# A change to a kernel

A Trainium2 kernel in raw Bass. Each change is traced through the code before it is run; then its result is given, and at the end why.

## The inputs

From the reference program:

~~~python
D_MODEL = 1024
BATCH = 1
SEQ = 256
DEPTH = 2
CHUNK = 64
HEAD_DIM = 64
D_POOL = D_MODEL // 4
POOL_WINDOWS = (2, 4, 8, 16)
N_POOL_GROUPS = len(POOL_WINDOWS)
POOL_GROUP = D_POOL // N_POOL_GROUPS
D_CHUNK = 3 * D_MODEL // 8
N_CHUNK_HEADS = D_CHUNK // HEAD_DIM
LEFT_CHUNKS = 8
BAND = (LEFT_CHUNKS + 1) * CHUNK
REL_CLIP = 128
D_SB = D_MODEL - D_POOL - D_CHUNK
N_SB_HEADS = D_SB // HEAD_DIM
SB_BLOCK = 128
D_IN = D_POOL + 3 * D_CHUNK + 3 * D_SB
D_FF = ((8 * D_MODEL // 3 + 127) // 128) * 128
N_EXPERTS = 8
TOP_K = 2
D_FF_EXPERT = D_FF
N_DENSE = (DEPTH + 1) // 2
N_MOE = DEPTH // 2
ALPHA = (2.0 * DEPTH) ** 0.25
BETA = (8.0 * DEPTH) ** -0.25
LN_EPS = 1e-5
RMS_EPS = 1e-6
NEG_INF = -1e30
GRID_W = 64
BLOCK = 128
NA_HEADS = 8
NA_ROW_K = 8
NA_COL_K = 16
SW_Q_HEADS = 8
SW_KV_HEADS = 2
SW_WINDOW = 128
DIFF_HEADS = 4
N_BRANCH = 3
BRANCH_W = 512
D_FF_2 = 2816
ROPE_THETA = 10000.0
EPS = 1e-6
NEG = -1e30
A_W = NA_HEADS * HEAD_DIM
B_QW = SW_Q_HEADS * HEAD_DIM
def setup_inputs(seed=0):
    out = dict(first_inputs(seed))
    for name, value in second_inputs(seed + 1).items():
        if name != "x":
            out[name + "_2"] = value
    return out
def setup_inputs(seed=0):
    import zlib
    import numpy as np
    out = dict(_drawn_inputs(seed))
    spreads = {}
    factors = {'pool_scale': 3.155, 'sw_sink_2': 8.0, 'diff_lambda_k1_2': 4.998, 'ffn2_post_g_2': 2.706}
    for name, (base, spread) in spreads.items():
        noise = np.random.default_rng([zlib.crc32(name.encode()), seed]).standard_normal(out[name].shape)
        drawn = base * np.exp(spread * noise) if base else spread * noise
        out[name] = __import__('jax').numpy.asarray(drawn.astype(out[name].dtype))
    for name, factor in factors.items():
        out[name] = (out[name] * factor).astype(out[name].dtype)
    return out
~~~

## The kernel

This version passes the check below. Parts that the changes do not touch are left out, as marked.

~~~python
import math
from contextlib import ExitStack
import numpy as np
import concourse.bass as bass
from concourse import mybir
F32 = mybir.dt.float32
F32R = mybir.dt.float32r
BF16 = mybir.dt.bfloat16
ALU = mybir.AluOpType
ACT = mybir.ActivationFunctionType
AX_X = mybir.AxisListType.X
P = 128
D = 1024
S = 256
TT = S // P
KD = D // P
HD = 64
N_LAYERS = 2
FF = 2816
FCH = 256
N_FCH = FF // FCH
N_EXPERTS = 8
CHUNK_HEADS = 6
SB_HEADS = 6
NA_HEADS = 8
# ... lines 26 to 30 left out
D_IN = 2560
REL_CLIP = 128
NA_ROWS = 4
GRID_W = 64
# ... lines 35 to 38 left out
SCALE = 1.0 / math.sqrt(HD)
POOL_WINDOWS = (2, 4, 8, 16)
QA, KA, VA, QB, KB, QC, KC, VC, GL = 0, 512, 1024, 1536, 2048, 2304, 2816, 3328, 3840
# ... lines 42 to 65 left out
class Chunk:
    def __init__(self, half, rest):
        self.half, self.rest = half, rest
    def at(self, base):
        return self.half * 2 + (self.rest + base)
    def turns(self, first):
        return self.half + (self.rest // 2 + first)
    def next(self, n=1):
        return Chunk(self.half, self.rest + n)
# ... lines 75 to 77 left out
def program(nc, a, out):
    with ExitStack() as ctx:
        def sb(name, shape, dt=F32):
            return ctx.enter_context(nc.sbuf_tensor(name, shape, dt))
        def sem(name):
            return ctx.enter_context(nc.semaphore(name))
        raw_a = sb("raw_a", [P, 2, 4096])
# ... lines 85 to 99 left out
        sc = sb("sc", [P, 2, TT, S])
        pT = sb("pT", [P, 2, TT, S])
        bias = sb("bias", [P, 2, TT, S])
        mask = sb("mask", [P, TT, S])
# ... lines 104 to 134 left out
        zcol = stat[:, 144:145]
        acc = ctx.enter_context(nc.psum_tensor("acc", [P, 4, 512], F32))
# ... lines 137 to 142 stand in the diff
        s_xin = sem("s_xin")
        s_al = [sem("s_al0"), sem("s_al1")]
        s_bl = sem("s_bl")
        s_ahi = sem("s_ahi")
        s_alo = sem("s_alo")
        s_aused = sem("s_aused")
# ... lines 149 to 151 left out
        s_pp = sem("s_pp")
        s_ppa = sem("s_ppa")
        s_ppv = sem("s_ppv")
        s_acc = sem("s_acc")
# ... lines 156 to 169 left out
        s_pool = sem("s_pool")
# ... lines 171 to 178 stand in the diff
        s_pv = sem("s_pv")
        s_o = sem("s_o")
        s_biasl = [sem("s_biasl0"), sem("s_biasl1")]
        s_bias = sem("s_bias")
# ... lines 183 to 188 stand in the diff
        s_plb = sem("s_plb")
# ... lines 190 to 212 left out
        GAINS = gain_rows()
        block = ctx.enter_context(nc.Block())
        def wide(w, cols, n=512):
            return w.rearrange("(k p) n -> p k n", p=P)[:, :, cols:cols + n]
        def ffn_walk(eng, experts, a_side, b_side, head, tail, final=False):
            head()
            if experts == 1:
                turns = (N_FCH - 1) // 2 - final
                with eng.Fori(0, turns) as i:
                    for r in range(2):
                        both(a_side, b_side, Chunk(i, r), 0, i * 2 + (r + 1), 0, i * 2 + r)
                if final:
                    for r in range(2):
                        both(a_side, b_side, Chunk(turns, r), 0, turns * 2 + r + 1, 0, turns * 2 + r)
                tail(Chunk((N_FCH - 1) // 2, 0), 0, N_FCH - 1)
                return
            def pair(ep, last):
                base = ep * N_FCH
                with eng.Fori(0, (N_FCH - 1) // 2) as i:
                    for r in range(2):
                        both(a_side, b_side, Chunk(i + base, r), ep * 2, i * 2 + (r + 1), ep * 2, i * 2 + r)
                both(a_side, b_side, Chunk(base + 5, 0), ep * 2 + 1, 0, ep * 2, N_FCH - 1)
                with eng.Fori(0, (N_FCH - 1) // 2) as i:
                    for r in range(2):
                        both(a_side, b_side, Chunk(i + base + 5, 1 + r), ep * 2 + 1, i * 2 + (r + 1),
                             ep * 2 + 1, i * 2 + r)
                if not last:
                    both(a_side, b_side, Chunk(base + 10, 1), ep * 2 + 2, 0, ep * 2 + 1, N_FCH - 1)
            with eng.Fori(0, experts // 2 - 1) as ep:
                pair(ep, False)
            pair(experts // 2 - 1, True)
            tail(Chunk((experts // 2) * N_FCH - 1, 1), experts - 1, N_FCH - 1)
# ... lines 245 to 248 left out
        def _(sp):
            n = Tally()
            sp.dma_start(x[:, :, :], a["x"][0].rearrange("(t p) d -> p t d", p=P)).then_inc(s_xin, 16)
            n["b"] = 1
            def weight(src, k, cols):
                slot = n["a"] % 2
                if n["a"] >= 2:
                    sp.wait_ge(s_alo, n["a"] - 1)
                dst = raw_a[:, slot, 0:k * cols].rearrange("p (k n) -> p k n", k=k)
                for j in range(2):
# ... lines 259 to 296 stand in the diff
                        weight(wide(w, GL + 1024 * br + 512 * j), KD, 512)
# ... lines 298 to 304 stand in the diff
        @block.tensor
        def _(pe):
# ... lines 307 to 376 left out
                def gate_up(c, e, j):
                    slot = (a0 + c.rest) % 2
                    pe.wait_ge(s_alo, c.at(a0 + 1))
                    if c.rest == 0:
                        wait_pp()
                    else:
                        pe.wait_ge(s_ppv, c.half * 4 + (2 * c.rest + ppv0))
                    wh = hi_a[:, slot, :].rearrange("p (g k n) -> p g k n", g=2, k=KD)
                    wl = lo_a[:, slot, :].rearrange("p (g k n) -> p g k n", g=2, k=KD)
                    for tt in range(TT):
                        for k in range(KD):
                            ts = slice(tt * P, (tt + 1) * P)
                            mm = split3(pp[:, tt, :], uT_hi[:, k, ts], uT_lo[:, k, ts], wh[:, :, k, :],
                                        wl[:, :, k, :], k == 0, k == KD - 1)
                        mm.then_inc(s_pp, 1)
# ... lines 392 to 414 left out
                def side_b(c, e, j):
                    down(c, False)
                    turn(c.next())
# ... lines 418 to 430 left out
            def attention(kind, q0, k0, v0, maps):
# ... lines 432 to 452 left out
                def pt(it):
                    I = i0 + it
                    if I >= 2:
                        pe.wait_ge(s_pte, I - 1)
                    if kind == "diff":
# ... lines 458 to 464 stand in the diff
                            mm = nc.tensor.transpose(acc[:, 2 + I % 2, kt * S + tt * P:kt * S + (tt + 1) * P],
                                                     w[:, tt, kt * P:(kt + 1) * P], ident[:, :])
                    mm.then_inc(s_pt, 1)
                def pv(it):
                    I = i0 + it
# ... lines 470 to 503 left out
                pv(items - 1)
                n["map"] += maps
# ... lines 506 to 511 stand in the diff
                if n["acc"]:
                    pe.wait_ge(s_accfree, n["acc"])
# ... lines 514 to 560 left out
            for l in range(N_LAYERS):
# ... lines 562 to 582 left out
                ffn(1, l + 1 == N_LAYERS)
        @block.scalar
# ... lines 585 to 598 stand in the diff
                for g in range(groups):
                    n["g"] += 1
                    act.wait_ge(s_tps, n["g"])
# ... lines 602 to 633 stand in the diff
                        act.wait_ge(s_pp, c.half * 4 + (2 * c.rest + tt + 1 + pp0))
                        nc.scalar.activation(rows[:, tt, 0:FCH], pp[:, tt, 0:FCH], ACT.Silu).then_inc(s_ppa, 1)
                def down_side(c):
                    act.wait_ge(s_tps, c.at(g0 + 1))
                    nc.scalar.activation(hT_hi[:, 0:2, :].rearrange("p k s -> p (k s)"), tp[:, (g0 + c.rest) % 2, :],
                                         ACT.Copy).then_inc(s_thi, 1)
                    act.wait_ge(s_bl, c.half * 32 + 16 * (c.rest + b0))
# ... lines 641 to 657 stand in the diff
                n["g"] += k
                n["pp"] += 2 * k
            def squares(srcs, final=None):
                for k, (src, col, b) in enumerate(srcs):
# ... lines 662 to 669 left out
                    nc.scalar.activation(scratch, src, ACT.Square, bias=b, accum_out=ss[:, col:col + 1]) \
                      .then_inc(s_ss, 1)
# ... lines 672 to 678 stand in the diff
                                                accum_out=psums[:, M % 4, tt:tt + 1])
                if kind == "sw":
                    h = m // 2 + 4 * (m % 2)
# ... lines 682 to 701 stand in the diff
                n["m0"], n["i0"] = n["map"], n["item"]
                def pair():
# ... lines 704 to 706 left out
                      .then_inc(s_qkT, 1)
# ... lines 708 to 715 stand in the diff
                    I = n["i0"] + it
# ... lines 717 to 737 left out
                act.wait_ge(s_nmean, n["nmean"])
# ... lines 739 to 744 stand in the diff
            for i in range(N_LAYERS):
# ... lines 746 to 751 left out
# ... lines 752 to 762 stand in the diff
                    n["pp"] += 2
                ffn(N_EXPERTS if i == 1 else 1)
# ... lines 765 to 768 left out
            for l in range(N_LAYERS):
# ... lines 770 to 782 left out
                nc.scalar.activation(lam_e[:, :], lam_s[:, :], ACT.Exp).then_inc(s_lame, 1)
                pre()
                for br, (kind, cols) in enumerate((("na", ((0, 512), (512, 512), (1024, 512))),
                                                   ("sw", ((0, 512), (512, 256))),
                                                   ("diff", ((0, 512), (512, 512), (1024, 512))))):
                    for c0, width in cols:
# ... lines 789 to 808 stand in the diff
        def _(dve):
            n = Tally()
            def link(ins):
                n["dve"] += 1
                ins.then_inc(s_dve, 1)
                dve.wait_ge(s_dve, n["dve"])
            def signal(s):
                dve.sem_inc(s, 1)
            def lo_chunk_a():
                slot = n["a"] % 2
                n["a"] += 1
                dve.wait_ge(s_ahi, n["a"])
                nc.vector.tensor_tensor(lo_a[:, slot, :], raw_a[:, slot, :], hi_a[:, slot, :].bitcast(F32),
                                        ALU.subtract).then_inc(s_alo, 1)
            def lo_groups(hi, lo, groups):
                for g in range(groups):
# ... lines 825 to 827 left out
                    nc.vector.tensor_tensor(lo[:, 2 * g:2 * g + 2, :].rearrange("p k s -> p (k s)"),
                                            tp[:, (n["g"] - 1) % 2, :],
# ... lines 830 to 839 stand in the diff
# ... lines 840 to 844 left out
# ... lines 845 to 851 stand in the diff
                    nc.vector.tensor_tensor(lo_a[:, slot, :], raw_a[:, slot, :], hi_a[:, slot, :].bitcast(F32),
                                            ALU.subtract).then_inc(s_alo, 1)
                def hidden(c, e):
                    for tt in range(TT):
                        dve.wait_ge(s_ppa, c.half * 4 + (2 * c.rest + tt + 1 + ppa0))
                        o, s, u = rows[:, tt, FCH:2 * FCH], rows[:, tt, 0:FCH], pp[:, tt, FCH:2 * FCH]
                        if experts == 1:
                            ins = nc.vector.tensor_tensor(o, s, u, ALU.mult)
                        else:
                            ins = nc.vector.scalar_tensor_tensor(out=o, in0=s, scalar=gates[:, tt, bass.ds(e, 1)],
                                                                 in1=u, op0=ALU.mult, op1=ALU.mult)
                        ins.then_inc(s_ppv, 1)
                def down_side(c):
                    dve.wait_ge(s_thi, c.at(hi0 + 1))
                    nc.vector.tensor_tensor(hT_lo[:, 0:2, :].rearrange("p k s -> p (k s)"), tp[:, (g0 + c.rest) % 2, :],
                                            hT_hi[:, 0:2, :].rearrange("p k s -> p (k s)").bitcast(F32),
                                            ALU.subtract).then_inc(s_tlo, 1)
                    dve.wait_ge(s_bhi, c.at(b0 + 1))
# ... lines 870 to 881 stand in the diff
# ... lines 882 to 886 left out
            def layer_norm():
                n["acc"] += 1
                dve.wait_ge(s_acc, n["acc"])
# ... lines 890 to 906 left out
            def rows_ready():
                signal(s_rows)
            def attention(kind, maps, dst, width):
# ... lines 910 to 913 left out
                def scores(m):
# ... lines 915 to 924 left out
                    else:
                        add = mask[:, :, :]
                    if kind == "diff":
                        ins = nc.vector.tensor_scalar(s_o_, s_in, SCALE, None, ALU.mult)
                    else:
                        ins = nc.vector.scalar_tensor_tensor(out=s_o_, in0=s_in, scalar=SCALE, in1=add, op0=ALU.mult,
                                                             op1=ALU.add)
                    link(ins)
                    signal(s_sc)
# ... lines 934 to 948 stand in the diff
                        link(nc.vector.tensor_reduce(negmax[:, M % 4, :], s_o_, AX_X, ALU.max, negate=True))
                        nc.vector.tensor_scalar(negmax[:, M % 4, :], negmax[:, M % 4, :], nsink[:, h:h + 1], None,
                                                ALU.min).then_inc(s_nm, 1)
# ... lines 952 to 960 stand in the diff
                        link(nc.vector.reciprocal(rsum[:, (M + k) % 4, :], psums[:, (M + k) % 4, :]))
                    link(nc.vector.tensor_scalar(rsum[:, (M + 1) % 4, :], rsum[:, (M + 1) % 4, :], nlam, None,
# ... lines 963 to 971 left out
                def output(it):
                    I, M = i0 + it, m0 + it
# ... lines 974 to 983 left out
                    else:
# ... lines 985 to 988 left out
                        ins = nc.vector.tensor_tensor(o, src, rsum[:, M % 4, :].unsqueeze(2).to_broadcast([P, TT, vw]),
                                                      ALU.mult)
                    ins.then_inc(s_o, 1)
                if not biased and kind != "diff":
                    n["maskl"] += 1
                    dve.wait_ge(s_mask, 16 * mask_index[kind][n["layer"]])
                for m in range(per):
# ... lines 996 to 1001 stand in the diff
                            scores(per * (it + 1) + m)
                        if kind == "diff":
# ... lines 1004 to 1010 stand in the diff
# ... lines 1011 to 1013 left out
            def rotate(width, regroup):
                heads = width // HD
# ... lines 1016 to 1043 left out
            signal(s_rows)
# ... lines 1045 to 1050 stand in the diff
                n["layer"] = i
# ... lines 1052 to 1071 left out
                for tt in range(TT):
                    for k, (c0, c1) in enumerate(((0, 256), (256, 640), (640, 1024))):
                        link(nc.vector.scalar_tensor_tensor(out=t[:, tt, c0:c1], in0=t[:, tt, c0:c1],
                                                            scalar=rstd[:, tt * 3 + k:tt * 3 + k + 1],
                                                            in1=vec[:, slot, c0:c1], op0=ALU.mult, op1=ALU.mult))
                signal(s_vecused)
# ... lines 1078 to 1087 stand in the diff
                    for tt in range(TT):
# ... lines 1089 to 1117 left out
            for l in range(N_LAYERS):
# ... lines 1119 to 1158 left out
                for br, (kind, cols) in enumerate((("na", ((0, 512), (512, 512), (1024, 512))),
# ... lines 1160 to 1185 left out
                        signal(s_vecused)
# ... lines 1187 to 1193 stand in the diff
                            ins = nc.vector.tensor_tensor(rows[:, tt, 1536 + 512 * j:2048 + 512 * j], pp[:, tt, :],
# ... lines 1195 to 1197 left out
                        signal(s_merge)
# ... lines 1199 to 1207 stand in the diff
                    for tt in range(TT):
                        gate = rows[:, tt, 1536:2560].rearrange("p (h c) -> p h c", h=2)
                        o = (merged if br == 0 else t)[:, tt, :].rearrange("p (h c) -> p h c", h=2)
                        link(nc.vector.tensor_tensor(o, gate, acc[:, 2 * tt:2 * tt + 2, :], ALU.mult))
# ... lines 1212 to 1223 stand in the diff
        def _(g):
            n = Tally()
            def link(ins):
                n["pool"] += 1
                ins.then_inc(s_pool, 1)
                g.wait_ge(s_pool, n["pool"])
# ... lines 1230 to 1248 left out
            def load_mask(which):
                if n["maskused"]:
# ... lines 1251 to 1257 stand in the diff
                        g.wait_ge(s_biasused, n["bl"] - 1)
                    load(h, n["bl"] % 2)
                    n["bl"] += 1
                start(0)
                for h in range(heads):
# ... lines 1263 to 1272 stand in the diff
                g.wait_ge(s_sum, n["sum"])
                nc.gpsimd.tensor_scalar(nmean, sm, -1.0 / D, None, ALU.mult).then_inc(s_nmean, 1)
# ... lines 1275 to 1280 stand in the diff
            g.dma_start(rt[:, :].rearrange("p (k e) -> p k e", k=KD),
# ... lines 1282 to 1297 left out
            for i in range(N_LAYERS):
                g.dma_start(pool_w[:, :, :], a["pool_w"][i].rearrange("g c d -> c g d")).then_inc(s_pw, 16)
                load_mask(0)
# ... lines 1301 to 1307 stand in the diff
                n["maskused"] += 1
# ... lines 1309 to 1313 left out
            for l in range(N_LAYERS):
                rms(2, [(0, 2, D, RMS_EPS)])
                load_gain()
# ... lines 1317 to 1336 stand in the diff
                n["sum"] += 1
# ... lines 1338 to 1368 left out
~~~

## The check

Each version is built for the chip and then run in the instruction-level simulator with its race detector on. The run must end, and the outputs must be finite and agree with the reference within bounds. A version can fail by a data race, a semaphore race, a deadlock, NaN or inf, wrong values, a read of memory that it has not written, or a refusal by the build. The simulator fills memory that was never written with NaN and refuses most reads of bytes that still belong to an earlier tile.

## Change 1, to the kernel above

~~~diff
--- before.py
+++ after.py
@@ -137,6 +137,7 @@
         pp = ctx.enter_context(nc.psum_tensor("pp", [P, TT, 512], F32))
         tp = ctx.enter_context(nc.psum_tensor("tp", [P, 2, 512], F32))
         ext1 = nc.dram_tensor("chunk_bias_rows", [12, 511], F32, kind="Internal").ap()
+        na_bias = nc.dram_tensor("na_bias", [NA_HEADS, S, S], F32, kind="Internal").ap()
         ext2 = nc.dram_tensor("na_bias_rows", [112, 127], F32, kind="Internal").ap()
         s_const = sem("s_const")
         s_zero = sem("s_zero")
@@ -171,8 +172,9 @@
         s_qk = sem("s_qk")
         s_sc = sem("s_sc")
         s_nm = sem("s_nm")
-        s_ln = sem("s_ln")
+        s_keep = sem("s_keep")
         s_exp = sem("s_exp")
+        s_sbw = sem("s_sbw")
         s_comb = sem("s_comb")
         s_pt = sem("s_pt")
         s_pte = sem("s_pte")
@@ -183,6 +185,8 @@
         s_biasused = sem("s_biasused")
         s_mask = sem("s_mask")
         s_maskused = sem("s_maskused")
+        s_nbld = [sem("s_nbld0"), sem("s_nbld1")]
+        s_nbst = [sem("s_nbst0"), sem("s_nbst1")]
         s_ext = sem("s_ext")
         s_pw = sem("s_pw")
         s_pla = sem("s_pla")
@@ -259,38 +263,71 @@
                     sp.dma_start(dst[:, j * k // 2:(j + 1) * k // 2, :], src[:, j * k // 2:(j + 1) * k // 2, :]) \
                       .then_inc(s_al[slot], 16)
                 n["a"] += 1
-            def ffn(wg, wu, wd, experts, f0g, f0u):
-                a0, b0 = n["a"], n["b"]
+            def gate_up(weights, slot, e, j):
+                wg, wu, _, f0u = weights
+                for g, (w, f0) in enumerate(((wg, 0), (wu, f0u))):
+                    v = w[bass.ds(e * D, D), bass.ds(j * FCH + f0, FCH)]
+                    sp.dma_start(raw_a[:, slot, g * 2048:(g + 1) * 2048].rearrange("p (k n) -> p k n", k=KD),
+                                 v.rearrange("(k p) n -> p k n", p=P)).then_inc(s_al[slot], 16)
+            def first(weights, j):
+                sp.wait_ge(s_alo, n["a"] - 1)
+                gate_up(weights, n["a"] % 2, 0, j)
+                n["a"] += 1
+            def ffn(weights, experts, ahead=None):
+                a0, b0 = n["a"] - 2, n["b"]
                 def side_a(c, e, j):
-                    slot = (a0 + c.rest) % 2
-                    sp.wait_ge(s_alo, c.at(a0 - 1))
-                    for g, (w, f0) in enumerate(((wg, f0g), (wu, f0u))):
-                        v = w[bass.ds(e * D, D), bass.ds(j * FCH + f0, FCH)]
-                        sp.dma_start(raw_a[:, slot, g * 2048:(g + 1) * 2048].rearrange("p (k n) -> p k n", k=KD),
-                                     v.rearrange("(k p) n -> p k n", p=P)).then_inc(s_al[slot], 16)
+                    sp.wait_ge(s_alo, c.at(a0 + 1))
+                    gate_up(weights, (a0 + c.rest) % 2, e, j)
                 def side_b(c, e, j):
                     sp.wait_ge(s_blo, c.at(b0))
-                    v = wd[bass.ds(e * FF + j * FCH, FCH), :]
+                    v = weights[2][bass.ds(e * FF + j * FCH, FCH), :]
                     sp.dma_start(raw_b[:, :].rearrange("p (k n) -> p k n", k=2),
                                  v.rearrange("(k p) n -> p k n", p=P)).then_inc(s_bl, 16)
-                ffn_walk(sp, experts, side_a, side_b, lambda: side_a(Chunk(0, 0), 0, 0), side_b)
-                n["a"] += experts * N_FCH
+                def expert(e, half, odd, last):
+                    with sp.Fori(0, (N_FCH - 3) // 2) as i:
+                        for r in range(2):
+                            side_a(Chunk(i + half, odd + r), e, i * 2 + (r + 2))
+                            side_b(Chunk(i + half, odd + r), e, i * 2 + r)
+                    side_a(Chunk(half + 4, odd), e, N_FCH - 1)
+                    side_b(Chunk(half + 4, odd), e, N_FCH - 3)
+                    if last:
+                        n["a"] = a0 + experts * N_FCH
+                    for r in range(2):
+                        c = Chunk(half + 4, odd + 1 + r)
+                        if not last:
+                            side_a(c, e + 1, r)
+                        elif ahead:
+                            ahead(r)
+                        side_b(c, e, N_FCH - 2 + r)
+                if experts == 1:
+                    expert(0, 0, 0, True)
+                else:
+                    with sp.Fori(0, experts // 2 - 1) as ep:
+                        expert(ep * 2, ep * N_FCH, 0, False)
+                        expert(ep * 2 + 1, ep * N_FCH + 5, 1, False)
+                    expert(experts - 2, (experts // 2 - 1) * N_FCH, 0, False)
+                    expert(experts - 1, (experts // 2 - 1) * N_FCH + 5, 1, True)
                 n["b"] += experts * N_FCH
+            dense = (a["ffn_wg"][0], a["ffn_wu"][0], a["ffn_wd"][0], 0)
+            moe = (a["moe_wg"][0].rearrange("e d f -> (e d) f"), a["moe_wu"][0].rearrange("e d f -> (e d) f"),
+                   a["moe_wd"][0].rearrange("e f d -> (e f) d"), 0)
+            ffn1 = [(a["ffn1_w_gu_2"][l], a["ffn1_w_gu_2"][l], a["ffn1_w_down_2"][l], FF) for l in range(N_LAYERS)]
+            ffn2 = [(a["ffn2_w_gu_2"][l], a["ffn2_w_gu_2"][l], a["ffn2_w_down_2"][l], FF) for l in range(N_LAYERS)]
             for i in range(N_LAYERS):
-                for j in range(D_IN // 512):
+                for j in range(2 if i else 0, D_IN // 512):
                     weight(wide(a["w_in"][i], 512 * j), KD, 512)
                 for j in range(2):
                     weight(wide(a["w_out"][i], 512 * j), KD, 512)
+                first((dense, moe)[i], 0)
+                first((dense, moe)[i], 1)
                 if i == 0:
-                    ffn(a["ffn_wg"][0], a["ffn_wu"][0], a["ffn_wd"][0], 1, 0, 0)
+                    ffn(dense, 1, lambda j: weight(wide(a["w_in"][1], 512 * j), KD, 512))
                 else:
-                    ffn(a["moe_wg"][0].rearrange("e d f -> (e d) f"), a["moe_wu"][0].rearrange("e d f -> (e d) f"),
-                        a["moe_wd"][0].rearrange("e f d -> (e f) d"), N_EXPERTS, 0, 0)
+                    ffn(moe, N_EXPERTS, lambda j: first(ffn1[0], j))
             for l in range(N_LAYERS):
-                ffn(a["ffn1_w_gu_2"][l], a["ffn1_w_gu_2"][l], a["ffn1_w_down_2"][l], 1, 0, FF)
                 w = a["w_in_2"][l]
-                for br, cols in enumerate((((QA, 512), (KA, 512), (VA, 512)), ((QB, 512), (KB, 256)),
-                                           ((QC, 512), (KC, 512), (VC, 512)))):
+                ffn(ffn1[l], 1, lambda j: weight(wide(w, (QA, KA)[j]), KD, 512))
+                for br, cols in enumerate((((VA, 512),), ((QB, 512), (KB, 256)), ((QC, 512), (KC, 512), (VC, 512)))):
                     for c0, width in cols:
                         weight(wide(w, c0, width), KD, width)
                     for j in range(2):
@@ -298,7 +335,9 @@
                     weight(a["w_branch_2"][l, br].rearrange("(k p) n -> p k n", p=P), 4, 1024)
                 for j in range(2):
                     weight(wide(a["w_out_2"][l], 512 * j), KD, 512)
-                ffn(a["ffn2_w_gu_2"][l], a["ffn2_w_gu_2"][l], a["ffn2_w_down_2"][l], 1, 0, FF)
+                first(ffn2[l], 0)
+                first(ffn2[l], 1)
+                ffn(ffn2[l], 1, (lambda j: first(ffn1[l + 1], j)) if l + 1 < N_LAYERS else None)
             sp.wait_ge(s_x, 2 * N_LAYERS + 3 * N_LAYERS)
             sp.dma_start(out[0].rearrange("(t p) d -> p t d", p=P), x[:, :, :]).then_inc(s_out, 16)
             sp.wait_ge(s_out, 16)
@@ -458,7 +497,12 @@
                         pe.wait_ge(s_comb, n["comb"] + it + 1)
                         w = bias[:, it % 2, :, :]
                     else:
-                        pe.wait_ge(s_exp, m0 + it + 1)
+                        if kind == "sb":
+                            n["sbw"] += 1
+                            pe.wait_ge(s_sbw, n["sbw"])
+                        else:
+                            n["exp"] += 1
+                            pe.wait_ge(s_exp, n["exp"])
                         w = sc[:, (m0 + it) % 2, :, :]
                     for kt in range(2):
                         for tt in range(TT):
@@ -506,6 +550,7 @@
                 n["item"] += items
                 if kind == "diff":
                     n["comb"] += items
+                    n["exp"] += maps
                 pe.wait_ge(s_o, n["item"])
             def pooling():
                 pe.wait_ge(s_pw, 32 + 16 * n["plc"])
@@ -585,14 +630,13 @@
         def _(act):
             n = Tally()
             landed = [0, 0]
-            used = []
             n["b"] = n["bu"] = 1
-            def hi_chunk_a():
+            def hi_chunk_a(freed=None):
                 slot = n["a"] % 2
                 landed[slot] += 32
                 act.wait_ge(s_al[slot], landed[slot])
-                if n["a"] >= 2:
-                    act.wait_ge(*used[n["a"] - 2])
+                if freed:
+                    act.wait_ge(*freed)
                 nc.scalar.activation(hi_a[:, slot, :], raw_a[:, slot, :], ACT.Copy).then_inc(s_ahi, 1)
                 n["a"] += 1
             def hi_groups(dst, groups):
@@ -602,32 +646,25 @@
                     nc.scalar.activation(dst[:, 2 * g:2 * g + 2, :].rearrange("p k s -> p (k s)"),
                                          tp[:, (n["g"] - 1) % 2, :], ACT.Copy).then_inc(s_thi, 1)
             def project_copy(c0, width=512):
-                hi_chunk_a()
                 act.wait_ge(s_pp, n["pp"] + 1)
                 nc.scalar.activation(rows[:, 0, c0:c0 + width], pp[:, 0, 0:width], ACT.Copy).then_inc(s_ppa, 2)
                 n["pp"] += 2
-                used.append((s_pp, n["pp"]))
-            def out_chunks(chunks):
-                for j in range(chunks):
-                    hi_chunk_a()
-                    if j + 1 < chunks:
-                        n["aused"] += 1
-                        used.append((s_aused, n["aused"]))
-                    else:
-                        used.append((s_acc, n["acc"] + 1))
+                hi_chunk_a((s_pp, n["pp"]))
+            def out_chunk(last):
+                if last:
+                    hi_chunk_a((s_acc, n["acc"] + 1))
+                else:
+                    n["aused"] += 1
+                    hi_chunk_a((s_aused, n["aused"]))
             def ffn(experts, final=False):
                 a1, b0, g0, pp0, bu0 = n["a"], n["b"], n["g"], n["pp"], n["bu"]
                 last = experts * N_FCH - 1
                 base = list(landed)
                 def hi_next(c):
-                    if final and isinstance(c.half, int) and c.at(0) == last:
+                    if final and isinstance(c.half, int) and c.at(0) >= last - 1:
                         return
                     slot = (a1 + c.rest) % 2
                     act.wait_ge(s_al[slot], c.turns(0) * 32 + (base[slot] + 32))
-                    if c.rest == 0:
-                        act.wait_ge(*used[-1])
-                    else:
-                        act.wait_ge(s_pp, c.half * 4 + (2 * c.rest + pp0))
                     nc.scalar.activation(hi_a[:, slot, :], raw_a[:, slot, :], ACT.Copy).then_inc(s_ahi, 1)
                 def silu(c):
                     for tt in range(TT):
@@ -641,17 +678,16 @@
                     act.wait_ge(s_bused, c.at(bu0))
                     nc.scalar.activation(hi_b[:, :], raw_b[:, :], ACT.Copy).then_inc(s_bhi, 1)
                 def head():
+                    silu(Chunk(0, 0))
                     hi_next(Chunk(0, 0))
-                    silu(Chunk(0, 0))
                 def body_a(c, e, j):
                     down_side(Chunk(c.half, c.rest - 1))
+                    silu(c)
                     hi_next(c)
-                    silu(c)
                 ffn_walk(act, experts, body_a, lambda c, e, j: None, head, lambda c, e, j: down_side(c), final)
                 k = experts * N_FCH
                 for c in range(k):
                     landed[(a1 + c) % 2] += 32
-                    used.append((s_pp, pp0 + 2 * (c + 1)))
                 n["bu"] += k - 1
                 n["a"] += k
                 n["b"] += k
@@ -672,7 +708,8 @@
                     n["ss"] += 1
             def soft_exp(m, kind):
                 M = n["m0"] + m
-                act.wait_ge(s_nm, M + 1)
+                n["nm"] += 1
+                act.wait_ge(s_nm, n["nm"])
                 for tt in range(TT):
                     last = nc.scalar.activation(sc[:, M % 2, tt, :], sc[:, M % 2, tt, :], ACT.Exp,
                                                 bias=negmax[:, M % 4, tt:tt + 1],
@@ -682,20 +719,12 @@
                     last = nc.scalar.activation(esink[:, M % 4, :], negmax[:, M % 4, :], ACT.Exp,
                                                 bias=sink[:, h:h + 1])
                 last.then_inc(s_exp, 1)
-            def sb_log(m):
+            def sb_sigmoids(m):
                 M = n["m0"] + m
                 act.wait_ge(s_sc, M + 1)
-                z, w = sc[:, M % 2, :, :], bias[:, m % 2, :, :]
-                nc.scalar.activation(w, z, ACT.Abs).then_inc(s_ln, 1)
-                act.wait_ge(s_ln, n["ln"] + 1)
-                nc.scalar.activation(w, w, ACT.Exp, scale=-1.0).then_inc(s_ln, 1)
-                act.wait_ge(s_ln, n["ln"] + 2)
-                nc.scalar.activation(w, w, ACT.Ln, bias=1.0).then_inc(s_ln, 1)
-                n["ln"] += 3
-            def sb_exp(m):
-                M = n["m0"] + m
-                act.wait_ge(s_nm, M + 1)
-                nc.scalar.activation(sc[:, M % 2, :, :], sc[:, M % 2, :, :], ACT.Exp).then_inc(s_exp, 1)
+                z = sc[:, M % 2, :, :]
+                nc.scalar.activation(bias[:, m % 2, :, :], z, ACT.Sigmoid, scale=-1.0)
+                nc.scalar.activation(z, z, ACT.Sigmoid).then_inc(s_keep, 1)
             def attention(kind, maps):
                 items = maps // 2 if kind == "diff" else maps
                 per = maps // items
@@ -708,8 +737,7 @@
                     n["qkT"] += 1
                 def soften(m):
                     if kind == "sb":
-                        sb_log(m)
-                        sb_exp(m)
+                        sb_sigmoids(m)
                     else:
                         soft_exp(m, kind)
                 def copy_pT(it):
@@ -739,6 +767,7 @@
             act.wait_ge(s_zero, 3)
             act.wait_ge(s_const, 48)
             hi_chunk_a()
+            hi_chunk_a()
             act.wait_ge(s_rt, 16)
             nc.scalar.activation(rt_hi[:, :], rt[:, :], ACT.Copy).then_inc(s_rhi, 1)
             act.wait_ge(s_ext, 64)
@@ -752,11 +781,12 @@
                 squares([(t[:, tt, c0:c1], tt * 3 + k, 0.0) for tt in range(TT)
                          for k, (c0, c1) in enumerate(((0, 256), (256, 640), (640, 1024)))])
                 hi_groups(uT_hi, 4)
-                out_chunks(2)
-                n["acc"] += 1
+                out_chunk(False)
                 wait_nmean()
                 squares([(x[:, tt, :], tt, nmean[:, tt:tt + 1]) for tt in range(TT)])
                 hi_groups(uT_hi, 4)
+                out_chunk(True)
+                n["acc"] += 1
                 if i == 1:
                     act.wait_ge(s_rnt, 1)
                     nc.scalar.activation(logit[:, :, :], logit[:, :, :], ACT.Exp).then_inc(s_rex, 1)
@@ -789,20 +819,22 @@
                         project_copy(c0, width)
                     attention(kind, 8)
                     for j in range(2):
-                        hi_chunk_a()
                         n["pp"] += 2
                         n["gl"] += 1
                         act.wait_ge(s_merge, n["gl"])
-                        used.append((s_pp, n["pp"]))
                         g = rows[:, :, 1536 + 512 * j:2048 + 512 * j]
                         nc.scalar.activation(g, g, ACT.Sigmoid).then_inc(s_ppa, 2)
+                        hi_chunk_a((s_pp, n["pp"]))
                     hi_groups(hT_hi, 2)
-                    out_chunks(1)
+                    out_chunk(True)
                     n["acc"] += 1
                 hi_groups(uT_hi, 4)
-                out_chunks(2)
+                out_chunk(False)
                 post()
+                n["acc"] -= 1
                 pre()
+                out_chunk(True)
+                n["acc"] += 1
                 ffn(1, l + 1 == N_LAYERS)
                 post()
         @block.vector
@@ -830,10 +862,10 @@
                                             hi[:, 2 * g:2 * g + 2, :].rearrange("p k s -> p (k s)").bitcast(F32),
                                             ALU.subtract).then_inc(s_tlo, 1)
             def project_copy(c0, width=512):
-                lo_chunk_a()
                 n["pp"] += 2
                 dve.wait_ge(s_pp, n["pp"])
                 nc.vector.tensor_copy(rows[:, 1, c0:c0 + width], pp[:, 1, 0:width]).then_inc(s_ppv, 2)
+                lo_chunk_a()
             def gain():
                 slot = n["vec"] % 2
                 dve.wait_ge(s_vec[slot], 16 * (n["vec"] // 2 + 1))
@@ -845,7 +877,7 @@
             def ffn(experts, final=False):
                 a1, b0, g0, hi0, ppa0 = n["a"], n["b"], n["g"], n["thi"], n["ppa"]
                 def lo_next(c):
-                    if final and isinstance(c.half, int) and c.at(0) == N_FCH - 1:
+                    if final and isinstance(c.half, int) and c.at(0) >= N_FCH - 2:
                         return
                     slot = (a1 + c.rest) % 2
                     dve.wait_ge(s_ahi, c.at(a1 + 1))
@@ -870,12 +902,12 @@
                     nc.vector.tensor_tensor(lo_b[:, :], raw_b[:, :], hi_b[:, :].bitcast(F32),
                                             ALU.subtract).then_inc(s_blo, 1)
                 def head():
+                    hidden(Chunk(0, 0), 0)
                     lo_next(Chunk(0, 0))
-                    hidden(Chunk(0, 0), 0)
                 def body_a(c, e, j):
                     down_side(Chunk(c.half, c.rest - 1))
+                    hidden(c, e)
                     lo_next(c)
-                    hidden(c, e)
                 ffn_walk(dve, experts, body_a, lambda c, e, j: None, head, lambda c, e, j: down_side(c), final)
                 k = experts * N_FCH
                 n["a"] += k
@@ -934,15 +966,6 @@
                     if biased:
                         signal(s_biasused)
                     if kind == "sb":
-                        w = bias[:, m % 2, :, :]
-                        n["ln"] += 3
-                        dve.wait_ge(s_ln, n["ln"])
-                        link(nc.vector.scalar_tensor_tensor(out=w, in0=s_o_, scalar=0.0, in1=w, op0=ALU.max,
-                                                            op1=ALU.add))
-                        for tt in range(TT):
-                            link(nc.vector.tensor_tensor_scan(w[:, tt, ::-1], w[:, tt, ::-1],
-                                                              zcol.to_broadcast([P, S]), 0.0, ALU.add, ALU.add))
-                        nc.vector.tensor_tensor(s_o_, s_o_, w, ALU.subtract).then_inc(s_nm, 1)
                         return
                     if kind == "sw":
                         h = m // 2 + 4 * (m % 2)
@@ -952,9 +975,21 @@
                     else:
                         nc.vector.tensor_reduce(negmax[:, M % 4, :], s_o_, AX_X, ALU.max, negate=True) \
                           .then_inc(s_nm, 1)
+                def stick(m):
+                    M = m0 + m
+                    keep, w = bias[:, m % 2, :, :], sc[:, M % 2, :, :]
+                    n["keep"] += 1
+                    dve.wait_ge(s_keep, n["keep"])
+                    for tt in range(TT):
+                        ins = nc.vector.tensor_tensor_scan(keep[:, tt, ::-1], keep[:, tt, ::-1],
+                                                           zcol.to_broadcast([P, S]), 1.0, ALU.mult, ALU.add)
+                        if tt:
+                            link(ins)
+                    nc.vector.tensor_tensor(w[:, :, 0:S - 1], w[:, :, 0:S - 1], keep[:, :, 1:S], ALU.mult) \
+                      .then_inc(s_sbw, 1)
                 def combine(it):
                     M = m0 + 2 * it
-                    dve.wait_ge(s_exp, M + 2)
+                    dve.wait_ge(s_exp, n["exp"] + 2 * it + 2)
                     if i0 + it >= 2:
                         dve.wait_ge(s_pt, i0 + it - 1)
                     for k in range(2):
@@ -996,6 +1031,8 @@
                     scores(m)
                 if kind == "diff":
                     combine(0)
+                if kind == "sb":
+                    stick(0)
                 for it in range(items):
                     if it + 1 < items:
                         for m in range(per):
@@ -1004,7 +1041,11 @@
                             combine(it + 1)
                     if it >= 1:
                         output(it - 1)
+                    if kind == "sb" and it + 1 < items:
+                        stick(it + 1)
                 output(items - 1)
+                if kind != "sb":
+                    n["exp"] += maps
                 n["map"] += maps
                 n["item"] += items
                 dve.wait_ge(s_o, n["item"])
@@ -1045,6 +1086,7 @@
             signal(s_blo)
             dve.wait_ge(s_ext, 64)
             lo_chunk_a()
+            lo_chunk_a()
             dve.wait_ge(s_rhi, 1)
             nc.vector.tensor_tensor(rt_lo[:, :], rt[:, :], rt_hi[:, :].bitcast(F32), ALU.subtract).then_inc(s_rlo, 1)
             for i in range(N_LAYERS):
@@ -1078,10 +1120,10 @@
                 rows_ready()
                 lo_groups(uT_hi, uT_lo, 4)
                 lo_chunk_a()
-                lo_chunk_a()
                 layer_norm()
                 rows_ready()
                 lo_groups(uT_hi, uT_lo, 4)
+                lo_chunk_a()
                 if i == 1:
                     n["pp"] += 2
                     dve.wait_ge(s_pp, n["pp"])
@@ -1187,7 +1229,6 @@
                     rows_ready()
                     slot = gain()
                     for j in range(2):
-                        lo_chunk_a()
                         for tt in range(TT):
                             n["pp"] += 1
                             dve.wait_ge(s_pp, n["pp"])
@@ -1199,9 +1240,9 @@
                         signal(s_ppv)
                         signal(s_ppv)
                         n["ppa"] += 2
+                        lo_chunk_a()
                     signal(s_vecused)
                     lo_groups(hT_hi, hT_lo, 2)
-                    lo_chunk_a()
                     n["acc"] += 1
                     dve.wait_ge(s_acc, n["acc"])
                     dve.wait_ge(s_ppa, n["ppa"])
@@ -1212,12 +1253,14 @@
                         if br:
                             link(nc.vector.tensor_tensor(merged[:, tt, :], merged[:, tt, :], t[:, tt, :], ALU.add))
                     signal(s_accfree)
-                rows_ready()
+                    if br == 2:
+                        rows_ready()
+                    lo_chunk_a()
                 lo_groups(uT_hi, uT_lo, 4)
-                lo_chunk_a()
                 lo_chunk_a()
                 post()
                 pre()
+                lo_chunk_a()
                 ffn(1, l + 1 == N_LAYERS)
                 post()
         @block.gpsimd
@@ -1251,7 +1294,7 @@
                     g.wait_ge(s_maskused, n["maskused"])
                 g.dma_start(mask[:, :, :], a["c_masks"][which].rearrange("(t p) k -> p t k", p=P)).then_inc(s_mask, 16)
                 n["mask"] += 1
-            def biases(load, heads, per_load):
+            def biases(load, heads, masked=True):
                 g.wait_ge(s_mask, 16 * n["mask"])
                 def start(h):
                     if n["bl"] >= 2:
@@ -1263,10 +1306,13 @@
                     if h + 1 < heads:
                         start(h + 1)
                     k = n["bias"]
-                    n["landed%d" % (k % 2)] += per_load
+                    n["landed%d" % (k % 2)] += 16
                     g.wait_ge(s_biasl[k % 2], n["landed%d" % (k % 2)])
-                    nc.gpsimd.tensor_tensor(bias[:, k % 2, :, :], bias[:, k % 2, :, :], mask[:, :, :], ALU.add) \
-                      .then_inc(s_bias, 1)
+                    if masked:
+                        nc.gpsimd.tensor_tensor(bias[:, k % 2, :, :], bias[:, k % 2, :, :], mask[:, :, :], ALU.add) \
+                          .then_inc(s_bias, 1)
+                    else:
+                        g.sem_inc(s_bias, 1)
                     n["bias"] += 1
             def layer_norm():
                 n["sum"] += 1
@@ -1275,6 +1321,13 @@
                 rms(2, [(0, 2, D, LN_EPS)])
                 load_gain()
                 load_gain()
+            def store_bias(h):
+                slot = h % 2
+                g.wait_ge(s_nbld[slot], 64 * (n["nb_n%d" % slot] + 1))
+                n["nb_n%d" % slot] += 1
+                link(nc.gpsimd.tensor_tensor(bias[:, slot, :, :], bias[:, slot, :, :], mask[:, :, :], ALU.add))
+                g.dma_start(na_bias[h].rearrange("(t p) k -> p t k", p=P), bias[:, slot, :, :]) \
+                 .then_inc(s_nbst[slot], 16)
             g.dma_start(ident[:, :], a["c_ident"]).then_inc(s_const, 16)
             g.dma_start(rope[:, :, :, :], a["c_rope"].rearrange("c (t p) d -> p c t d", p=P)).then_inc(s_const, 16)
             g.dma_start(earlier[:, :], a["c_earlier"]).then_inc(s_const, 16)
@@ -1301,7 +1354,7 @@
                 def chunk_bias(h, slot):
                     src = bass.AP(ext1.tensor, (i * CHUNK_HEADS + h) * 511, [[1, P], [P, TT], [1, S]])
                     g.dma_start(bias[:, slot, :, :], src).then_inc(s_biasl[slot], 16)
-                biases(chunk_bias, CHUNK_HEADS, 16)
+                biases(chunk_bias, CHUNK_HEADS)
                 load_gain()
                 g.wait_ge(s_bias, n["bias"])
                 load_mask(1)
@@ -1317,20 +1370,34 @@
                 for k, name in enumerate(("q1", "k1", "q2", "k2")):
                     g.dma_start(lam4[:, k, :], row_bcast(a["diff_lambda_%s_2" % name][l])).then_inc(s_lam, 16)
                 g.dma_start(sink[:, :], row_bcast(a["sw_sink_2"][l])).then_inc(s_lam, 16)
+                load_mask(2)
+                g.wait_ge(s_mask, 16 * n["mask"])
+                for h in range(NA_HEADS):
+                    slot = h % 2
+                    if h >= 2:
+                        n["nb_st%d" % slot] += 16
+                        g.wait_ge(s_nbst[slot], n["nb_st%d" % slot])
+                    for r in range(NA_ROWS):
+                        src = bass.AP(ext2.tensor, ((l * NA_HEADS + h) * 7 + r) * 127,
+                                      [[1, GRID_W], [127, NA_ROWS], [1, GRID_W]])
+                        dst = bias[64 * (r % 2):64 * (r % 2) + 64, slot, r // 2, :]
+                        g.dma_start(dst.rearrange("p (a b) -> p a b", a=NA_ROWS), src).then_inc(s_nbld[slot], 16)
+                    n["nb_ld%d" % slot] += 64
+                    if h >= 1:
+                        store_bias(h - 1)
+                store_bias(NA_HEADS - 1)
+                for slot in range(2):
+                    n["nb_st%d" % slot] += 16
+                    g.wait_ge(s_nbst[slot], n["nb_st%d" % slot])
+                load_mask(3)
                 rms(2, [(0, 2, D, RMS_EPS)], 0.5)
                 load_gain()
                 rms(2, [(0, 2, D, RMS_EPS)])
                 load_gain()
-                load_mask(2)
-                def na_bias(h, slot):
-                    for r in range(NA_ROWS):
-                        src = bass.AP(ext2.tensor, ((l * NA_HEADS + h) * 7 + r) * 127,
-                                      [[1, GRID_W], [127, NA_ROWS], [1, GRID_W]])
-                        dst = bias[64 * (r % 2):64 * (r % 2) + 64, slot, r // 2, :]
-                        g.dma_start(dst.rearrange("p (a b) -> p a b", a=NA_ROWS), src).then_inc(s_biasl[slot], 16)
-                biases(na_bias, NA_HEADS, 64)
-                g.wait_ge(s_bias, n["bias"])
-                load_mask(3)
+                def load_na(h, slot):
+                    g.dma_start(bias[:, slot, :, :], na_bias[h].rearrange("(t p) k -> p t k", p=P)) \
+                     .then_inc(s_biasl[slot], 16)
+                biases(load_na, NA_HEADS, masked=False)
                 n["maskused"] += 1
                 load_gain()
                 load_gain()
~~~

### Trace

1. Hunks, in order.
- New DRAM `na_bias` [8,256,256]; `s_ln` goes; `s_keep`, `s_sbw`, `s_nbld[2]`, `s_nbst[2]` come.
- sync: the A weights (`raw_a`, `s_al`, `s_alo`) load two chunks ahead across phase borders; the B loads keep `s_bl`/`s_blo`.
- tensor: `pt` waits on `s_sbw` or on a counted `s_exp`.
- scalar: `used` goes; `hi_chunk_a(freed)` and `hi_next` run after the copy or silu; the sb log/exp becomes two Sigmoids into `bias` and `sc`.
- vector: `lo_chunk_a`/`lo_next` move the same way; `stick` replaces the sb tail; `s_exp` is counted.
- gpsimd: the masked NA bias goes to DRAM at the layer's start and is reloaded by `load_na`; `load_mask(2)` and `load_mask(3)` move up.

2. Sync in layer 0. Five `w_in` and two `w_out` chunks give n["a"]=7. The two `first` calls load 7 and 8, so n=9 and a0=7. In `expert`, i=0 r=0 loads index 9: slot (7+0)%2=1, wait `c.at(a0+1)`=8, which is lo of index 7, the previous owner of slot 1. i=3 r=1 loads j=9, index 16, wait 15. `side_a(Chunk(4,0))` loads j=10, index 17, slot 1, wait 16. Then n["a"]=18; `weight` takes 18 in slot 0 with wait 17, and 19 with wait 18. B goes j=0..7, then 8, 9, 10. No chunk is missing or doubled, as layer 1 starts its range at 2.

3. MoE: do odd experts keep parity? half=ep*11+5 and odd=1 give chunk 22ep+11, correct. The tail chunks 9 and 10 load (e+1, 0) and (e+1, 1), which are chunks 11 and 12. The loop reaches ep=2, so e+1 is at most 6. The last expert sets n["a"]=a0+88 before `ahead`. Each load adds 32 on its slot and waits for that slot's previous lo, so two loads never share a partial count.

4. Scalar and vector, project phase. The start casts 0 and 1. `project_copy` k copies, then casts k+2 after `(s_pp, n["pp"])`, PE's end with chunk k. hi_a is also read by the lo subtraction of chunk k; PE waited for `s_alo` before using k, so that is covered. lo_a of k+2 waits for `s_ahi` k+3, which follows the same s_pp. After five copies chunks 5 and 6 (w_out) are ready. `out_chunk(False)` puts 7 over 5 after `s_aused`; `out_chunk(True)` puts 8 over 6 after `s_acc` acc+1, with `n["acc"] += 1` afterwards. Vector's two `lo_chunk_a` calls stand in the same places. At i=1 both engines do chunk 8 before their router step, so no cycle forms.

5. FFN. The removed waits were `used[-1]` and the s_pp one. Now `silu(c)` waits for `2c+tt+1+pp0`, both halves, before `hi_next(c)` overwrites the slot of chunk c. c=0: slot (9+0)%2=1, `turns(0)`=0, wait base+32. c=1: slot 0, base+32. c=2: slot 1, base+64. c=10 is index 19, the second chunk of the next phase, and `landed` advances for 11 chunks, matching. `lo_next(0)` waits for `s_ahi` 10, index 9. In the final FFN the walk peels Chunk(4,0) and Chunk(4,1), so c=9 and 10 are ints and skipped on both engines (last-1=9, N_FCH-2=9); nine casts cover the remaining nine chunks.

6. Does a cycle arise through sync's order? `side_b(c)` follows `side_a` for chunk c+2, which waits for lo of chunk c, made by `lo_next(c-2)` (or before the FFN). Scalar and vector need B chunk c only in `down_side(c)`, later. The tail holds too: `ahead(1)` needs `lo_next(8)`, before B chunk 10 is needed.

7. Second program, branches. FFN1 casts QA and KA. Three copies cast VA, GL0, GL1. Gate j=0 casts w_branch, j=1 the next branch's first chunk, `out_chunk(True)` the second, over w_branch after `s_acc`. For diff these are w_out 0 and 1. Vector signals `s_merge` and both `s_ppv` before its moved `lo_chunk_a`, so scalar's sigmoid and cast can proceed. After br 2 `rows_ready()` precedes the lo; scalar does `out_chunk(True)` before `hi_groups`, consistent.

8. `n["acc"] -= 1` after scalar's `post()` looks odd. If `post` adds one, `out_chunk(True)` waits for the w_out count and the next line restores it. The body of `post` is left out; the FFN2 chunk 1 cast rests on it.

9. Stick-breaking values. Old: exp(z_k − Σ_{j≥k} softplus(z_j)) = σ(z_k)·Π_{j>k} σ(−z_j). New: a reversed scan with initial 1.0, mult then add zero, gives the inclusive product; `w[0:S-1] *= keep[1:S]` shifts by one and leaves column 255 with factor 1. Masked z gives σ(−z)=1 and σ(z)=0, so no NaN. Both SBUF inputs are full 128-partition tiles, so they start in the same quadrant.

10. Ordering there. The first Sigmoid has no increment; the second has `s_keep`. The Trainium skill states that ScalarE and VectorE queues are strict FIFO, so the later completion covers the earlier one; likewise the linked second scan covers the first. The second Sigmoid overwrites z in place after the first read it, with no wait between them. Bias slot reuse: sigmoids(2) waits for `s_sc`, signalled after a linked `scores(2)`, behind stick(0) and stick(1). Vector's order is scores 0, stick 0, scores 1, stick 1, scores 2, output 0, stick 2; even if pv(0) stands behind pt(1), pt(1) needs only stick 1.

11. Counts. `s_nm` and `s_exp` now rise only for non-sb maps; scalar counts nm per `soft_exp`. PE counts exp per `pt`, plus 8 for diff; vector adds maps when not sb. `combine(it)` waits for exp+2it+2. `s_sbw` is one per item on both sides.

12. gpsimd bias pre-pass. h=0 loads slot 0 (64), h=1 loads slot 1 and stores 0 after wait 64; h=2 waits for s_nbst0≥16, then loads. h=4 waits for 32, h=6 for 48, the end for 64. Layer 1 continues at 80; `nb_n` goes on from 4. The add is linked before its store is issued. All stores are awaited before `load_na`, so the DRAM read is ordered as the skill's rule on dependent DMAs asks. Layer 1's stores follow layer 0's reads, awaited through `s_biasl`.

13. Mask: mask 2 is awaited, read only by linked adds, then `load_mask(3)` overwrites it. `load_mask(2)` itself waits for `s_maskused`. `s_biasl` now rises 16 per load, matching `+= 16`. `g.sem_inc(s_bias, 1)` follows the sequencer wait for the landed DMA, and no add that increments s_bias is pending, since `g.wait_ge(s_bias, n["bias"])` stands after the chunk biases.

14. Is `bias` idle during FFN1? sb and diff reads end before the x that the first `rms` of the layer measures. The printed FFN uses rows, hT, raw, hi, lo and tp, never `bias`. Where `squares` puts `scratch` is left out.

15. Forecast. No printed line fails. The riskiest new access is the early write of `bias` during FFN1, closed by the leading `rms(2, ...)` and the final `s_nbst` waits; next is the scalar cast after `n["acc"] -= 1`. The version is expected to pass, with some doubt from the unseen bodies.

Verdict before the run: it passes the check (chance of passing: 80 in 100).

### Result

The version passed the check.

## Why change 1 passed

A near version deadlocked:

~~~text
DeadlockException: Deadlock detected!
simulate(): machine quiescent with 10 timeline(s) still parked — deadlock:
  Core 0: SP waits for DVE, DVE waits for ACT, ACT waits for SP.
  The program has branches, so an instruction said to be still to come may never run.
  Core 0: SP is stuck at I-121 (DMACopy, kernel.py:278): s_blo (Sem110) is 10 and must be >= 11. DVE I-10008 (TensorTensor, kernel.py:867) adds 1 on each pass of its loop, and DVE is stuck in that loop at I-10022; 28 more instructions would add to it.
[cut]
~~~

From that version to this one:

~~~diff
--- before.py
+++ after.py
@@ -264,36 +264,69 @@
                       .then_inc(s_al[slot], 16)
                 n["a"] += 1
-            def ffn(wg, wu, wd, experts, f0g, f0u):
-                a0, b0 = n["a"], n["b"]
+            def gate_up(weights, slot, e, j):
+                wg, wu, _, f0u = weights
+                for g, (w, f0) in enumerate(((wg, 0), (wu, f0u))):
+                    v = w[bass.ds(e * D, D), bass.ds(j * FCH + f0, FCH)]
+                    sp.dma_start(raw_a[:, slot, g * 2048:(g + 1) * 2048].rearrange("p (k n) -> p k n", k=KD),
+                                 v.rearrange("(k p) n -> p k n", p=P)).then_inc(s_al[slot], 16)
+            def first(weights, j):
+                sp.wait_ge(s_alo, n["a"] - 1)
+                gate_up(weights, n["a"] % 2, 0, j)
+                n["a"] += 1
+            def ffn(weights, experts, ahead=None):
+                a0, b0 = n["a"] - 2, n["b"]
                 def side_a(c, e, j):
-                    slot = (a0 + c.rest) % 2
-                    sp.wait_ge(s_alo, c.at(a0 - 1))
-                    for g, (w, f0) in enumerate(((wg, f0g), (wu, f0u))):
-                        v = w[bass.ds(e * D, D), bass.ds(j * FCH + f0, FCH)]
-                        sp.dma_start(raw_a[:, slot, g * 2048:(g + 1) * 2048].rearrange("p (k n) -> p k n", k=KD),
-                                     v.rearrange("(k p) n -> p k n", p=P)).then_inc(s_al[slot], 16)
+                    sp.wait_ge(s_alo, c.at(a0 + 1))
+                    gate_up(weights, (a0 + c.rest) % 2, e, j)
                 def side_b(c, e, j):
                     sp.wait_ge(s_blo, c.at(b0))
-                    v = wd[bass.ds(e * FF + j * FCH, FCH), :]
+                    v = weights[2][bass.ds(e * FF + j * FCH, FCH), :]
                     sp.dma_start(raw_b[:, :].rearrange("p (k n) -> p k n", k=2),
                                  v.rearrange("(k p) n -> p k n", p=P)).then_inc(s_bl, 16)
-                ffn_walk(sp, experts, side_a, side_b, lambda: side_a(Chunk(0, 0), 0, 0), side_b)
-                n["a"] += experts * N_FCH
+                def expert(e, half, odd, last):
+                    with sp.Fori(0, (N_FCH - 3) // 2) as i:
+                        for r in range(2):
+                            side_a(Chunk(i + half, odd + r), e, i * 2 + (r + 2))
+                            side_b(Chunk(i + half, odd + r), e, i * 2 + r)
+                    side_a(Chunk(half + 4, odd), e, N_FCH - 1)
+                    side_b(Chunk(half + 4, odd), e, N_FCH - 3)
+                    if last:
+                        n["a"] = a0 + experts * N_FCH
+                    for r in range(2):
+                        c = Chunk(half + 4, odd + 1 + r)
+                        if not last:
+                            side_a(c, e + 1, r)
+                        elif ahead:
+                            ahead(r)
+                        side_b(c, e, N_FCH - 2 + r)
+                if experts == 1:
+                    expert(0, 0, 0, True)
+                else:
+                    with sp.Fori(0, experts // 2 - 1) as ep:
+                        expert(ep * 2, ep * N_FCH, 0, False)
+                        expert(ep * 2 + 1, ep * N_FCH + 5, 1, False)
+                    expert(experts - 2, (experts // 2 - 1) * N_FCH, 0, False)
+                    expert(experts - 1, (experts // 2 - 1) * N_FCH + 5, 1, True)
                 n["b"] += experts * N_FCH
+            dense = (a["ffn_wg"][0], a["ffn_wu"][0], a["ffn_wd"][0], 0)
+            moe = (a["moe_wg"][0].rearrange("e d f -> (e d) f"), a["moe_wu"][0].rearrange("e d f -> (e d) f"),
+                   a["moe_wd"][0].rearrange("e f d -> (e f) d"), 0)
+            ffn1 = [(a["ffn1_w_gu_2"][l], a["ffn1_w_gu_2"][l], a["ffn1_w_down_2"][l], FF) for l in range(N_LAYERS)]
+            ffn2 = [(a["ffn2_w_gu_2"][l], a["ffn2_w_gu_2"][l], a["ffn2_w_down_2"][l], FF) for l in range(N_LAYERS)]
             for i in range(N_LAYERS):
-                for j in range(D_IN // 512):
+                for j in range(2 if i else 0, D_IN // 512):
                     weight(wide(a["w_in"][i], 512 * j), KD, 512)
                 for j in range(2):
                     weight(wide(a["w_out"][i], 512 * j), KD, 512)
+                first((dense, moe)[i], 0)
+                first((dense, moe)[i], 1)
                 if i == 0:
-                    ffn(a["ffn_wg"][0], a["ffn_wu"][0], a["ffn_wd"][0], 1, 0, 0)
+                    ffn(dense, 1, lambda j: weight(wide(a["w_in"][1], 512 * j), KD, 512))
                 else:
-                    ffn(a["moe_wg"][0].rearrange("e d f -> (e d) f"), a["moe_wu"][0].rearrange("e d f -> (e d) f"),
-                        a["moe_wd"][0].rearrange("e f d -> (e f) d"), N_EXPERTS, 0, 0)
+                    ffn(moe, N_EXPERTS, lambda j: first(ffn1[0], j))
             for l in range(N_LAYERS):
-                ffn(a["ffn1_w_gu_2"][l], a["ffn1_w_gu_2"][l], a["ffn1_w_down_2"][l], 1, 0, FF)
                 w = a["w_in_2"][l]
-                for br, cols in enumerate((((QA, 512), (KA, 512), (VA, 512)), ((QB, 512), (KB, 256)),
-                                           ((QC, 512), (KC, 512), (VC, 512)))):
+                ffn(ffn1[l], 1, lambda j: weight(wide(w, (QA, KA)[j]), KD, 512))
+                for br, cols in enumerate((((VA, 512),), ((QB, 512), (KB, 256)), ((QC, 512), (KC, 512), (VC, 512)))):
                     for c0, width in cols:
                         weight(wide(w, c0, width), KD, width)
@@ -303,5 +336,7 @@
                 for j in range(2):
                     weight(wide(a["w_out_2"][l], 512 * j), KD, 512)
-                ffn(a["ffn2_w_gu_2"][l], a["ffn2_w_gu_2"][l], a["ffn2_w_down_2"][l], 1, 0, FF)
+                first(ffn2[l], 0)
+                first(ffn2[l], 1)
+                ffn(ffn2[l], 1, (lambda j: first(ffn1[l + 1], j)) if l + 1 < N_LAYERS else None)
             sp.wait_ge(s_x, 2 * N_LAYERS + 3 * N_LAYERS)
             sp.dma_start(out[0].rearrange("(t p) d -> p t d", p=P), x[:, :, :]).then_inc(s_out, 16)
~~~

The riskiest place is the border between phases. `hi_next(c)` and `lo_next(c)` now convert the A chunk two ahead, so in a one-expert FFN that is not the final one `hi_next` for chunk 9 converts the next phase's first chunk (index 18 in layer 0).

`down_side` for B chunk 9 comes after that on both engines. It produces the `s_blo` increment that SP awaits before loading B chunk 10. With b0 = 1, that wait is 11.

The near version's `ffn_walk(sp, ...)` placed the load of B chunk 10 in its tail, before any load of the next phase. SP waited for `s_blo`, DVE's `lo_next` waited for ACT's cast, and ACT waited for SP's load. The message prints this ring: "SP waits for DVE, DVE waits for ACT, ACT waits for SP", with `s_blo` at 10 and 11 needed. The initial signal plus chunks 0 to 8 makes 10. That DVE's wait is the one in `lo_next` and that ACT's missing load is index 18 follow from the code and the count of 10; the message names neither.

Here `ahead(r)` stands before `side_b(c, e, N_FCH - 2 + r)`, so the next phase's first chunk is issued before B chunk 9 and its second before B chunk 10. Later `weight` loops skip what `ahead` took. In the final FFN, with `ahead` None, `c.at(0) >= last - 1` and `c.at(0) >= N_FCH - 2` drop the two conversions. The rule, that a queue stopped at a wait issues nothing behind it, is shown by the message.

On a chip. No chip run of this version is shown, and a pass in the simulator leaves that open.

The trace in hindsight. The forecast was right. Step 6, with the counts of steps 2 and 5, decided it. It cleared the tail, but did not spell out the ring: `hi_next` of chunk 9 needs `ahead(0)` before B chunk 10 waits for `s_blo` 11. Steps 5 and 6 rested silently on the left-out `both`. Step 8 rested on the unseen `post`, and step 14 on the unseen `scratch`. The pass settles both admitted doubts for the simulator: the `s_acc` count after `n["acc"] -= 1` ended without hang or race, and the early writes of `bias` during FFN1 met no race.

To carry over. When consumers start converting a weight stream two chunks ahead, compare the loader's issue order with theirs at each phase's last chunks: the next phase's load must precede any load whose wait depends on its conversion.
